# A change to a kernel

A Trainium2 kernel in Tile. Each change is traced through the code before it is run; then its result is given, and at the end why.

## The inputs

From the reference program:

~~~python
D_MODEL = 1024
BATCH = 1
SEQ = 512
DEPTH = 2
GRID_W = 64
CTX_LEN = 256
HEAD_DIM = 128
A_HEADS = 4
A_KV_HEADS = 2
B_HEADS = 4
B_KV_HEADS = 2
Q_WIDTH = (A_HEADS + B_HEADS) * HEAD_DIM
KV_WIDTH = 2 * (A_KV_HEADS + B_KV_HEADS) * HEAD_DIM
BLOCK = 128
WINDOW = 128
ROPE_THETA = 10000.0
FNET_GROUPS = 4
D_FF = 2816
CONV_W = 3
N_MOD = 6
N_ATTN_LAYERS = (DEPTH + 1) // 2
N_FOURIER_LAYERS = DEPTH // 2
EPS = 1e-6
kernel_name = "hybrid_dit_attn_fnet_convffn"
F32 = jnp.float32
_drawn_inputs = setup_inputs
def setup_inputs(seed: int = 0) -> dict:
    key = jax.random.key(seed)
    ks = jax.random.split(key, 17)
    def nrm(k, shape, scale):
        return jax.random.normal(k, shape, F32) * scale
    return {
        "x": nrm(ks[0], (BATCH, SEQ, D_MODEL), 1.0),
        "c": nrm(ks[1], (BATCH, D_MODEL), 1.0),
        "ctx": nrm(ks[2], (BATCH, CTX_LEN, D_MODEL), 1.0),
        "c_ctx": nrm(ks[3], (D_MODEL,), 1.0),
        "mod_w": nrm(ks[4], (DEPTH, D_MODEL, N_MOD * D_MODEL), 0.5 * D_MODEL ** -0.5),
        "mod_b": nrm(ks[5], (DEPTH, N_MOD * D_MODEL), 0.02),
        "norm_g": 1.0 + nrm(ks[6], (DEPTH, 4, D_MODEL), 0.02),
        "attn_w_in": nrm(ks[7], (N_ATTN_LAYERS, D_MODEL, Q_WIDTH + KV_WIDTH), D_MODEL ** -0.5),
        "attn_w_out": nrm(ks[8], (N_ATTN_LAYERS, Q_WIDTH, D_MODEL), Q_WIDTH ** -0.5),
        "q_norm_g": 1.0 + nrm(ks[9], (N_ATTN_LAYERS, HEAD_DIM), 0.02),
        "k_norm_g": 1.0 + nrm(ks[10], (N_ATTN_LAYERS, HEAD_DIM), 0.02),
        "sink": nrm(ks[11], (N_ATTN_LAYERS, B_HEADS), 0.5),
        "fourier_w_out": nrm(ks[12], (N_FOURIER_LAYERS, D_MODEL, D_MODEL), D_MODEL ** -0.5),
        "ffn_w_up": nrm(ks[13], (DEPTH, D_MODEL, 2 * D_FF), D_MODEL ** -0.5),
        "ffn_conv_w": nrm(ks[14], (DEPTH, CONV_W, 2 * D_FF), CONV_W ** -0.5),
        "ffn_conv_b": nrm(ks[15], (DEPTH, 2 * D_FF), 0.02),
        "ffn_w_down": nrm(ks[16], (DEPTH, D_FF, D_MODEL), D_FF ** -0.5),
    }
def setup_inputs(seed=0):
    import zlib
    import numpy as np
    out = dict(_drawn_inputs(seed))
    spreads = {}
    factors = {'norm_g': 3.229, 'q_norm_g': 8.0, 'k_norm_g': 8.0, 'sink': 64.0, 'ffn_conv_b': 5.395}
    for name, (base, spread) in spreads.items():
        noise = np.random.default_rng([zlib.crc32(name.encode()), seed]).standard_normal(out[name].shape)
        drawn = base * np.exp(spread * noise) if base else spread * noise
        out[name] = __import__('jax').numpy.asarray(drawn.astype(out[name].dtype))
    for name, factor in factors.items():
        out[name] = (out[name] * factor).astype(out[name].dtype)
    return out
~~~

## The kernel

This version passes the check below. Parts that the changes do not touch are left out, as marked.

~~~python
import math
from contextlib import ExitStack, contextmanager
import numpy as np
import concourse.bass as bass
import concourse.tile as tile
from concourse import mybir
from concourse._compat import with_exitstack
F32 = mybir.dt.float32
F32R = mybir.dt.float32r
BF16 = mybir.dt.bfloat16
I32 = mybir.dt.int32
AF = mybir.ActivationFunctionType
ALU = mybir.AluOpType
AX = mybir.AxisListType
PSUM = bass.MemoryType.PSUM
P = 128
D = 1024
KC = D // P
T = 512
TT = T // P
HT = T // 2
TC = 256
NK = TC + T
DFF = 2816
NF = DFF // P
GROUPS = [[(0, 8), (8, 6), (14, 8)], [(0, 4), (4, 6), (10, 6), (16, 6)]]
FIRST = 3
SUMS = [5, 7]
SEVEN = [(5, 6, 8, 10, 12, 14, 15, 17, 18, 20), (8, 9, 10, 11, 12, 13, 14, 15, 16, 17, 18, 19, 20, 21)]
GEMV = {0: (0, 5, 7), 1: (0, 2, 4, 6)}
DOWN = {8: 4, 9: 4, 10: 1, 11: 1, 12: 1, 13: 2, 14: 1, 15: 2, 16: 1, 17: 1, 18: 1, 19: 2, 20: 1, 21: 2}
NSKEW = [6, 5]
EPS = 1e-6
SCALE = P ** -0.5
NEG = -1e30
SK = 4
SW = 1
SWEEP = [3, 6]
GP = [1, 1]
BP = [4, 1]
SIDE = 16
STAT = 32
XW = 1088
CPAD, TPAD, ZPAD, UPAD = 32, 32, 32, 56
WPAD = 8
WARM = 36
HOT = [5, 5, 2]
HOT2 = [2, 2, 2]
START = ("M0 W0 R0 T0 B0 X0 W1 F00 X1 Q1 B1 M1 R1 T1 M2 F01 T2 F10 M3 F11 W2 T3 F20 Y2 M4 F21 T4 W3 F30 R2 F31 F02 F12 "
         "W4 F22 F32 M5 T5 W5 F40 F41 M6 T6 F42 W6 F50 F52 M7 T7 W7 F60 F62 F51 F61 F70 F71 F72")
FILL = [[1, 0, 1, 2, 1, 1, 1, 1],
# ... lines 52 to 58 left out
KEPT = 5
C_C, C_CC, C_MB, C_NG, C_CW, C_CB = 0, 8, 16, 112, 176, 440
C_SINK, C_ALL = 528, 532
K_ID, K_SEL, K_QD, K_ALL = 0, 128, 256, 260
@with_exitstack
def kernel_body(ctx: ExitStack, tc: tile.TileContext, a):
    nc = tc.nc
    V, S, G, PE, SY = nc.vector, nc.scalar, nc.gpsimd, nc.tensor, nc.sync
    cnt = [0]
    nbufs = {}
    def mk(pool, shape, dt=F32, tag=None, bufs=1):
        cnt[0] += 1
        n = nbufs.setdefault((id(pool), tag), (pool, bufs))[1]
        return pool.tile(shape, dt, tag=tag, name=f"{tag}_{cnt[0]}", bufs=n)
    @contextmanager
    def later(n):
        p = tc.cur_priority
        tc.cur_priority = p + n
        yield
        tc.cur_priority = p
    def f(ap):
        return ap.bitcast(F32)
    def mm3(out, ah, al, bh, bl, start, stop, skip=False):
        i = PE.matmul(out, lhsT=ah, rhs=bh, start=start, stop=False, skip_group_check=skip)
        PE.matmul(out, lhsT=ah, rhs=bl, start=False, stop=False, skip_group_check=skip)
        return i, PE.matmul(out, lhsT=al, rhs=bh, start=False, stop=stop, skip_group_check=skip)
    def follow(i, j):
        tc.add_manual_dep(i.ins, j.ins.name, mybir.DependencyInfo(
            mybir.DependencyClass.NoSync, mybir.DependencyReason.DATA), reason="order")
    fences = {}
    def fence():
        fences.clear()
        for i in nc.cur_bb.bb.instructions:
            fences[i.engine] = i.name
    def held(i):
        if i.ins.engine in fences:
            tc.add_manual_dep(i.ins, fences[i.ins.engine], mybir.DependencyInfo(
                mybir.DependencyClass.NoSync, mybir.DependencyReason.DATA), reason="fence")
    def split(h, l, src, eng=V):
        i = S.copy(out=h, in_=src), eng.tensor_tensor(out=l, in0=src, in1=f(h), op=ALU.subtract)
        for j in i:
            held(j)
    cp = ctx.enter_context(tc.tile_pool(name="cp", bufs=1))
    wp = ctx.enter_context(tc.tile_pool(name="wp", bufs=1))
    def raw(shape, src):
        t = mk(wp, shape, F32, "raw", 3)
        SY.dma_start(out=t, in_=src)
        return t
    def wpair(shape):
        if (id(wp), "wh") not in nbufs:
            mk(wp, [P, WPAD], F32, "wpad")
        return mk(wp, shape, F32R, "wh", 5), mk(wp, shape, F32R, "wl", 5)
    away = mk(ctx.enter_context(tc.tile_pool(name="dr", bufs=1, space=bass.MemoryType.DRAM)), [P, KC, T], F32, "away")
    cols = mk(cp, [P, C_ALL], F32, "cols")
    SY.dma_start(out=cols[:, :C_CW], in_=a["cols"][:, :C_CW])
    con = mk(cp, [P, K_ALL + 2], F32, "con")
    xT = mk(cp, [P, KC, T], F32, "xT")
    yT = mk(cp, [P, KC, T], F32, "yT")
    def two(tag):
        t = mk(cp, [P, KC * T + STAT], F32R, tag)
        return [t[:, o:o + KC * T].rearrange("p (k t) -> p k t", k=KC) for o in (0, STAT)]
    hh, hst = two("hh")
    ident = con[:, K_ID:K_ID + P]
    ones32 = mk(cp, [P, 32], F32, "ones32")
    hl, lst = two("hl")
    V.memset(ones32, 1.0)
    scol = cols[:, C_C:C_C + 16].rearrange("p (a b) -> p a b", a=2)
    eps = con[:, K_ALL:K_ALL + 1]
    once = con[:, K_ALL + 1:K_ALL + 2]
    V.memset(eps, EPS)
    mods = mk(cp, [P, 2, 6, KC], F32, "mods")
    der = mk(cp, [P, 2, 4, KC], F32, "der")
    def ng(l, i):
        return cols[:, C_NG + (l * 4 + i) * KC:C_NG + (l * 4 + i + 1) * KC]
    def newton(y, v, t):
        V.tensor_tensor(out=t, in0=y, in1=y, op=ALU.mult)
        V.scalar_tensor_tensor(out=t, in0=t, scalar=-0.5, in1=v, op0=ALU.mult, op1=ALU.mult)
        V.scalar_tensor_tensor(out=y, in0=t, scalar=1.5, in1=y, op0=ALU.add, op1=ALU.mult)
    def rsqrt(y, v, t):
        V.tensor_scalar(out=t.bitcast(I32), in0=v.bitcast(I32), scalar1=1, scalar2=None, op0=ALU.logical_shift_right)
        V.tensor_scalar(out=y.bitcast(I32), in0=t.bitcast(I32), scalar1=-1.0, scalar2=float(0x5F3759DF),
                        op0=ALU.mult, op1=ALU.add)
        for _ in range(3):
            newton(y, v, t)
    W4 = HT // 4
    def busy(ps, src, n):
        for _ in range(n):
            PE.matmul(ps[:32, :src.shape[1]], lhsT=ones32, rhs=src, start=True, stop=True)
    def stat_add(ps, sq, n, first, last):
        w = n // 4
        for j in range(4):
            PE.matmul(ps[32 * j:32 * j + 32, :w], lhsT=ones32, rhs=sq[:, j * w:(j + 1) * w], start=first, stop=last)
    def stat_x(ps, h, k):
        hs = halves[h]
        one = k > KC - 3
        if one or k % 2:
            sq = mk(cp, [P, T], F32, "sq", 2)
            n = 1 if one else 2
            S.activation(out=sq[:, :n * HT].rearrange("p (a b) -> p a b", a=n), in_=xT[:, k + 1 - n:k + 1, hs],
                         func=AF.Square)
            for i in range(n):
                with later(-10000 if i else 0):
                    stat_add(ps, sq[:, halves[i]], HT, i + 1 - n + k == 0, k == KC - 1)
    def rstd(ps):
        w = ps.shape[1]
        v, t, r = (mk(cp, [P, W4], F32, "st_" + c, n)[:, :w] for c, n in (("v", 2), ("t", 1), ("r", 1)))
        S.activation(out=r, in_=ps, func=AF.Abs_reciprocal_sqrt, bias=eps, scale=1.0 / D)
        V.tensor_scalar(out=v, in0=ps, scalar1=1.0 / D, scalar2=EPS, op0=ALU.mult, op1=ALU.add)
        V.tensor_tensor(out=t, in0=r, in1=r, op=ALU.mult)
        V.scalar_tensor_tensor(out=t, in0=t, scalar=-0.5, in1=v, op0=ALU.mult, op1=ALU.mult)
        V.scalar_tensor_tensor(out=v, in0=t, scalar=1.5, in1=r, op0=ALU.add, op1=ALU.mult)
        return v
    def stat_all(ps, sq, first, last):
        PE.matmul(ps[:, :HT], lhsT=ones32[:, :1].to_broadcast([P, P]), rhs=sq, start=first, stop=last)
    def rstd_all(ps):
        ps = ps[:, :HT]
        r, t, v = (mk(cp, [P, HT], F32, "md_t", 4) for _ in range(3))
        R = mk(cp, [P, HT], F32, "Rs", 3)
        S.activation(out=r, in_=ps, func=AF.Abs_reciprocal_sqrt, bias=eps, scale=1.0 / D)
        S.activation(out=v, in_=ps, func=AF.Identity, bias=eps, scale=1.0 / D)
        V.tensor_tensor(out=t, in0=r, in1=r, op=ALU.mult)
        V.scalar_tensor_tensor(out=t, in0=t, scalar=-0.5, in1=v, op0=ALU.mult, op1=ALU.mult)
        V.scalar_tensor_tensor(out=R, in0=t, scalar=1.5, in1=r, op0=ALU.add, op1=ALU.mult)
        return R
    def spread(r, pps, tag="misc"):
        Rs = mk(cp, [P, HT], F32, "Rs", 3)
        V.tensor_tensor(out=Rs.rearrange("p (j w) -> p j w", j=4), in0=r.unsqueeze(1).to_broadcast([P, 4, W4]),
                        in1=con[:, K_QD:K_QD + 4].unsqueeze(2).to_broadcast([P, 4, W4]), op=ALU.mult)
        R = mk(pps, [P, T], F32, tag, 2)
        PE.matmul(R[:, :HT], lhsT=con[:, K_SEL:K_SEL + P], rhs=Rs, start=True, stop=True)
        S.copy(out=Rs, in_=R[:, :HT])
        return Rs
    def stat_bcast(ps, pps, tag="misc"):
        return spread(rstd(ps[:, :W4]), pps, tag)
# ... lines 193 to 208 left out
    class YStat:
        def __init__(self, pool=None, direct=1, late=None):
            self.pool = pool
            self.late = late
            self.direct = direct
            self.acc = None
            self.n = [0, 0]
            self.ps = {}
            self.last = {0: [], 1: []}
        def add(self, pps, src, hs):
            sl = slice(hs[0] * HT, (hs[-1] + 1) * HT)
# ... lines 220 to 227 left out
            if self.late and hs == [1] and n >= KC - 3:
                sq = mk(self.late, [P, T], F32, "cv%d" % (n % 2), 2)
                S.activation(out=sq[:, sl], in_=src, func=AF.Square)
                self.last[1].append(sq)
                return
            if not (self.direct > 1 and n == KC - 1 and hs == [1]):
# ... lines 234 to 239 left out
            for h in hs:
                self.last[h].append(sq)
        def sums_all(self, pps, h):
            ps = mk(pps, [P, T], F32, "misc", 2)
            stat_all(ps, self.acc[:, halves[h]], True, False)
            stat_all(ps, self.last[h][0][:, halves[h]], False, True)
            return ps
        def sums(self, pps, h):
            for i, sqs in self.last.items():
                if sqs:
                    self.ps[i] = mk(pps, [P, T], F32, "misc", 2)
                    stat_add(self.ps[i], self.acc[:, halves[i]], HT, True, False)
                for sq in sqs:
                    stat_add(self.ps[i], sq[:, halves[i]], HT, False, sq is sqs[-1])
            self.last = {0: [], 1: []}
            return self.ps[h]
    def x_update(h, l, gi, R, k, eng=None):
        hs = halves[h]
        t = mk(cp, [P, HT], F32, "md_t", 4)
        m = V.scalar_tensor_tensor(out=t, in0=yT[:, k, hs], scalar=der[:, l, gi, k:k + 1], in1=R, op0=ALU.mult,
                               op1=ALU.mult)
        return m, (eng or (G if k % 2 else V)).tensor_tensor(out=xT[:, k, hs], in0=xT[:, k, hs], in1=t, op=ALU.add)
    def remod(h, am, bm, R, ks=range(KC), eng=None):
        hs = halves[h]
        mod_tiles([(hh[:, k, hs], hl[:, k, hs], xT[:, k, hs], am[:, k:k + 1], bm[:, k:k + 1]) for k in ks], R,
                  [yT[:, k, hs] for k in ks], eng)
    def boundary(ys, h, l, gi, pps, nxt=None, out=None):
        hs = halves[h]
        R = stat_bcast(ys.sums(pps, h), pps)
# ... lines 269 to 277 left out
        if nxt:
            R = stat_bcast(ps, pps)
# ... lines 280 to 282 left out
    class Plain:
        def __init__(self):
            self.acc = yT[:, 0, :]
            self.last = yT[:, KC - 1, :]
        def tiles(self, ys, h, l, gi, pps, am, urgent=False, eng=None, pe=False):
            hs = halves[h]
# ... lines 289 to 294 left out
            R = stat_bcast(ps, pps)
# ... lines 296 to 300 left out
            for k in range(KC):
                i = x_update(h, l, gi, R, k, eng)
                if urgent and k == 1:
                    follow(i[0], j)
                j = i[1]
                x = xT[:, k, hs]
# ... lines 307 to 311 left out
                else:
                    sq = mk(cp, [P, T], F32, "sq", 2)[:, :HT] if 0 < k < KC - 1 else (self.last if k else self.acc)[
                        :, hs]
                    S.activation(out=sq, in_=x, func=AF.Square)
# ... lines 316 to 319 left out
        def columns(self, h, pps):
            ps = mk(pps, [P, T], F32, "misc", 2)
            for i in range(2):
                t = 2 * h + i
                for n, s in enumerate((self.acc, self.last)):
                    PE.matmul(ps[:, 2 * i:2 * i + 2], lhsT=s[:, t * P:(t + 1) * P], rhs=ones32[:, :2], start=n == 0,
                              stop=n == 1)
            return rstd(ps[:, :4])
        def rows(self, h):
            return rstd(self.ps[:, h * W4:(h + 1) * W4])
    def derive(l, v):
        if v in (1, 4):
            V.scalar_tensor_tensor(out=der[:, l, v // 2, :], in0=mods[:, l, v, :], scalar=1.0, in1=ng(l, v // 2),
                                   op0=ALU.add, op1=ALU.mult)
        elif v in (2, 5):
            n = v // 2 + (v == 5)
            V.tensor_tensor(out=der[:, l, n, :], in0=mods[:, l, v, :], in1=ng(l, n), op=ALU.mult)
    def gemv_jobs(jobs, pps, away=None):
# ... lines 338 to 341 left out
        def load():
            if len(ws) < len(todo):
                l, v, kk = todo[len(ws)]
                src = a["mod_r"][6 * l + v - 2, kk]
                if not places:
                    ws.append(raw([P, 2, D], src))
                    return
                ws.append(places[len(ws) % 2])
                SY.dma_start(out=ws[-1], in_=src)
        if places:
# ... lines 352 to 377 left out
    def gemv_pair(l, v, pps, xp):
        w = [mk(xp.first, [P, D], F32, n, 4) for n in ("xh", "xl")]
        def load(kk):
            for i in range(2):
                SY.dma_start(out=w[i], in_=a["mod_r"][6 * l + v - 2, kk][:, i, :])
# ... lines 383 to 397 left out
    def gemv_end(l, v, acc, pps):
        ps = mk(pps, [P, T], F32, "misc", 2)
        for j in range(4):
            PE.matmul(ps[32 * j:32 * j + 32, :256], lhsT=ones32, rhs=acc[:, j * 256:(j + 1) * 256], start=True,
                      stop=True)
        rs = acc
        S.copy(out=rs[:, :256], in_=ps[:, :256])
        yield
        gemv_out(l, v, rs, pps)
    def gemv_out(l, v, rs, pps, tag="misc"):
        tp = mk(pps, [P, T], F32, tag, nbufs[id(pps), tag][1])
        for b in range(2):
            PE.transpose(out=tp[:, b * P:(b + 1) * P], in_=rs[:, b * P:(b + 1) * P], identity=ident)
        mo = C_MB + l * 48 + v * KC
        V.tensor_tensor(out=mods[:, l, v, :].rearrange("p (j b) -> p j b", b=2),
                        in0=tp[:, :256].rearrange("p (b j r) -> p j b r", b=2, r=32)[:, :, :, 0],
                        in1=cols[:, mo:mo + KC].rearrange("p (j b) -> p j b", b=2), op=ALU.add)
        derive(l, v)
    def gemv_early(jobs, places, accs, pps):
        ws = {}
        def load(n):
            if n < KC * len(jobs):
                (l, v), k = jobs[n // KC], n % KC
                ws[n] = places[n % len(places)]()
                SY.dma_start(out=ws[n], in_=a["mod_r"][6 * l + v - 2, k // 2][:, k % 2, :])
# ... lines 423 to 429 left out
        for n in range(KC * len(jobs)):
# ... lines 431 to 438 left out
            if k == KC - 1:
                ends.append(gemv_end(*jobs[n // KC], acc, pps))
            elif k in (1, 3):
                for e in ends:
# ... lines 443 to 447 left out
    def gemv_pe(pps):
        ps = mk(pps, [P, T], F32, "gm", 1)
        w = {}
        for k in range(KC):
            w[k] = raw([P, 2048], a["mod_p"][k])
            if k % 2:
                m = []
                for c in (k, k - 1):
                    for q in range(4):
                        with later(-10000 if m else 0):
                            m.append(PE.matmul(ps[32 * q:32 * q + 32, :], lhsT=spad[:, c, :],
                                               rhs=w[c][:, q * T:(q + 1) * T], start=c == 1, stop=c == KC - 2))
                        if c < k:
                            follow(m[-1], m[q])
            yield
        rs = mk(cp, [P, T], F32, "sq", 2)
# ... lines 464 to 467 left out
        V.tensor_tensor(out=mods[:, 0, 4:6, :].rearrange("p v k -> p (v k)").rearrange("p (j b) -> p j b", b=4),
                        in0=tp.rearrange("p (b j r) -> p j b r", b=4, r=32)[:, :, :, 0],
                        in1=cols[:, C_MB + 32:C_MB + 48].rearrange("p (j b) -> p j b", b=4), op=ALU.add)
# ... lines 471 to 473 left out
    def pump(it, n=1):
        for _ in range(n):
            next(it, None)
    def out_weights(u, xp):
        r = raw([P, KC, 256], a["w_out"][u])
        ws = []
        for i in range(2):
            wh, wl = (xp.weights if u >= 2 else wpair)([P, KC, P])
            split(wh, wl, r[:, :, i * P:(i + 1) * P])
            ws.append([(wh[:, k, :], wl[:, k, :]) for k in range(KC)])
        return ws
    with ExitStack() as es:
        ap = es.enter_context(tc.tile_pool(name="ap", bufs=1, reuse_waits="tile"))
        Q = yT.rearrange("p a b -> p (a b)").rearrange("p (t d) -> p t d", d=D)
        K = mk(ap, [P, 6, T], F32, "K")
# ... lines 489 to 498 left out
        def keys(kv, parts):
            b0 = 0
            for pt, n in parts:
                for b in range(n):
                    PE.transpose(out=pt[:, b * P:(b + 1) * P], in_=K[:, b0 + b, kv * P:(kv + 1) * P], identity=ident)
                split(kh[:, b0 * P:(b0 + n) * P], kl[:, b0 * P:(b0 + n) * P], pt[:, :n * P])
                b0 += n
        def values(kv):
            vh, vl = wpair([P, 6, P])
            split(vh, vl, Vv[:, :, kv * P:(kv + 1) * P])
            return vh, vl
        with ExitStack() as e1:
            pj = e1.enter_context(tc.tile_pool(name="pj", bufs=1, reuse_waits="tile"))
            pps = e1.enter_context(tc.tile_pool(name="pps", bufs=1, space=PSUM, reuse_waits="tile"))
# ... lines 513 to 517 left out
            def load_mod(c):
                if c == KC - 1:
                    for i in range(2):
                        SY.dma_start(out=tails[i], in_=a["mod_s"][c, :, 4 * i:4 * i + 4, :])
                    return
                if hold[c] is None:
                    hold[c] = raw([P, KC, 256], a["mod_s"][c])
                else:
                    SY.dma_start(out=hold[c], in_=a["mod_s"][c])
            kva = {}
            def load_kva(c):
                kva[c] = raw([P, 2, T], a["w_kva"][c])
            def load_x(o):
                for k in range(0, KC, 4):
                    SY.dma_start(out=xT[:, k:k + 4, halves[o]], in_=a["xT"][:, o, k:k + 4, :])
# ... lines 533 to 559 left out
            def mod_tile(c):
                w = [tails[k // 4][:, k % 4, :] if c == KC - 1 else hold[c][:, k, :] for k in range(KC)]
                ps = mk(pps, [P, T], F32, "misc", 2)
                for k in range(KC):
                    j = k % 4
                    PE.matmul(ps[32 * j:32 * j + 32, :256], lhsT=spad[:, k, :], rhs=w[k], start=k < 4,
                              stop=k >= 4)
                rs = mk(cp, [P, T], F32, "sq", 2)[:, :256]
                S.copy(out=rs, in_=ps[:, :256])
                mps[c] = ps, rs
            def mod_turn(c):
                ps, rs = mps.pop(c)
                for b in range(2):
                    PE.transpose(out=ps[:, (b + 2) * P:(b + 3) * P], in_=rs[:, b * P:(b + 1) * P], identity=ident)
                md = modc[:, c, :, :]
                V.reduce_sum(out=md, in_=ps[:, 256:].rearrange("p (b j r) -> p b r j", b=2, r=32)[:, :, 0:2, :],
                             axis=AX.X)
                V.tensor_tensor(out=md, in0=md, in1=cols[:, C_MB:C_MB + 16].rearrange("p (v k) -> p k v", v=2)[
                    :, c, :].unsqueeze(2).to_broadcast([P, 2, 2]), op=ALU.add)
                V.tensor_scalar(out=derc[:, c, :], in0=md[:, 1, :], scalar1=1.0, scalar2=ng(0, 0)[:, c:c + 1],
                                op0=ALU.add, op1=ALU.mult)
            sqx = mk(pj, [P, 6, HT], F32, "sqx")
            nsq = [0]
            def x_sums(src, n, eng=V, hot=0, ps=None, ks=range(KC)):
                if ps is None:
                    ps = mk(pps, [P, T], F32, "mm", 6)
                for k in ks:
                    sq = sqx[:, nsq[0] % 6, :]
                    nsq[0] += 1
                    if k % 2:
                        eng.tensor_tensor(out=sq[:, :n], in0=src[:, k, :], in1=src[:, k, :], op=ALU.mult)
                    else:
                        i = S.activation(out=sq[:, :n], in_=src[:, k, :], func=AF.Square)
                        if nsq[0] == 1:
                            follow(i, ahead)
                    stat_add(ps, sq, n, k == 0, k == KC - 1)
                busy(warm, sq[:, :n], hot)
# ... lines 597 to 630 left out
            def weights(c):
                if c % 2 == 0:
                    kw[c // 2] = wpair([P, 2, T])
                wh, wl = kw[c // 2]
                split(wh[:, c % 2, :], wl[:, c % 2, :], kva[c // 2][:, c % 2, :])
            ps0 = x_sums(xT[:, :, halves[0]], HT, V, HOT[0])
            def sums(i):
                ks = range(4 * i, 4 * i + 4)
                Rs[1] = x_sums(xT[:, :, halves[1]], HT, ps=Rs.get(1), ks=ks)
            def bcast(i, ps):
                Rs[i] = stat_bcast(ps, pps)
# ... lines 642 to 658 left out
            for s in START.split():
# ... lines 660 to 662 left out
                if pe:
                    if done is not None:
                        tc.add_manual_dep(pe[0], done, mybir.DependencyInfo(
                            mybir.DependencyClass.NoSync, mybir.DependencyReason.DATA), reason="order")
                    done = pe[-1].name
            S.activation(out=once, in_=modc[:, KC - 1, 0, 0:1], func=AF.Exp, scale=0.0)
            SY.dma_start(out=rope, in_=a["rope"])
            gqk = mk(cp, [P, HT], F32, "Rs", 3)
            SY.dma_start(out=gqk, in_=a["gqk"])
            mask = mk(cp, [P, HT], F32, "md_t", 4).rearrange("p (a b) -> p a b", a=2)
            SY.dma_start(out=mask, in_=a["mask"])
            V.tensor_copy(out=maskb, in_=mask)
            yf = yT.rearrange("p a b -> p (a b)").rearrange("p (n d) -> p n d", d=D)
            ce = []
            def context_place(i):
                if not ce:
                    ce.append(mk(pj, [P, KC, TC], F32, "cT").rearrange("p a b -> p (a b)").rearrange(
                        "p (n d) -> p n d", d=D))
                return ce[0][:, i, :]
            gate = gemv_early([(0, 2), (0, 3)], [lambda i=i: yf[:, i, :] for i in range(3)] + [
                lambda i=i: context_place(i) for i in range(2)],
                [yf[:, 3, :], sqx[:, 0:4, :].rearrange("p a b -> p (a b)")], pps)
            pump(gate)
            V.tensor_copy(out=identb, in_=ident)
            def roped(dst, src, t0, gcol, stats=None, last=G, first=False):
                n = src.shape[1]
                eng = V if gcol is None else last
                if stats is not None:
                    sq = mk(cp, [P, T], F32, "sq", 2)[:, :n * 256]
                    S.activation(out=sq.rearrange("p (t c) -> p t c", c=256), in_=src, func=AF.Square)
                if gcol is not None:
                    g = mk(cp, [P, T], F32, "sq", 2).rearrange("p (t c) -> p t c", t=2)[:, :n, :]
                    V.tensor_tensor(out=g.rearrange("p t (h d) -> p (t h) d", d=P),
                                    in0=src.rearrange("p t (h d) -> p (t h) d", d=P),
                                    in1=gqk[:, gcol:gcol + P].unsqueeze(1).to_broadcast([P, 2 * n, P]), op=ALU.mult)
                    src = g
                if stats is not None and not first:
                    V.reduce_sum(out=stats, in_=sq.rearrange("p (a d) -> p a d", d=P), axis=AX.X)
                t2 = mk(cp, [P, T], F32, "sq", 2).rearrange("p (t c) -> p t c", t=2)[:, :n, :]
                sv = src.rearrange("p t (h s d) -> p t h s d", s=2, d=64)
                tv = t2.rearrange("p t (h s d) -> p t h s d", s=2, d=64)
                for s in range(2):
                    eng.tensor_tensor(out=tv[:, :, :, s, :], in0=sv[:, :, :, 1 - s, :],
                                    in1=rope[:, 1, t0:t0 + n, s * 64:(s + 1) * 64].unsqueeze(2).to_broadcast(
                                        [P, n, 2, 64]), op=ALU.mult)
                d4 = dst.rearrange("p t (h d) -> p t h d", d=P)
                V.tensor_tensor(out=d4, in0=src.rearrange("p t (h d) -> p t h d", d=P),
                                in1=rope[:, 0, t0:t0 + n, :].unsqueeze(2).to_broadcast([P, n, 2, P]), op=ALU.mult)
                last.tensor_tensor(out=dst, in0=dst, in1=t2, op=ALU.add)
                if first:
                    V.reduce_sum(out=stats, in_=sq.rearrange("p (a d) -> p a d", d=P), axis=AX.X)
            kst = mk(pj, [P, 6, 2], F32, "kst")
            krs = mk(pj, [P, 12], F32, "krs")
            ktm = mk(pj, [P, 12], F32, "ktm")
            def k_out(dst, src, t0, is_ctx):
                if is_ctx:
                    S.copy(out=dst, in_=src)
                else:
                    roped(dst, src, t0, None)
            for ps, (sh, sl, t, b) in zip(acc, tiles):
                S.copy(out=Vv[:, b, 0:256], in_=ps[:, 256:512])
                src = ps[:, 0:256].unsqueeze(1)
                dst = K[:, b:b + 1, 0:256]
                if sh is ch:
                    sq = mk(cp, [P, T], F32, "sq", 2)[:, :256]
                    S.activation(out=sq, in_=src[:, 0, :], func=AF.Square)
                    V.tensor_tensor(out=dst.rearrange("p t (h d) -> p (t h) d", d=P),
                                    in0=src.rearrange("p t (h d) -> p (t h) d", d=P),
                                    in1=gqk[:, P:2 * P].unsqueeze(1).to_broadcast([P, 2, P]), op=ALU.mult)
                    V.reduce_sum(out=kst[:, b, :], in_=sq.rearrange("p (a d) -> p a d", d=P), axis=AX.X)
                else:
                    roped(dst, src, t, P, kst[:, b, :])
            kv = kst.rearrange("p a b -> p (a b)")
            V.tensor_scalar(out=kv, in0=kv, scalar1=1.0 / P, scalar2=EPS, op0=ALU.mult, op1=ALU.add)
            rsqrt(krs, kv, ktm)
            for b in range(6):
                for h in range(2):
                    sl_ = K[:, b, h * P:(h + 1) * P]
                    G.tensor_scalar(out=sl_, in0=sl_, scalar1=krs[:, 2 * b + h:2 * b + h + 1], scalar2=0.0,
                                    op0=ALU.mult, op1=ALU.add)
            def group_weights(g):
                r = raw([P, KC, 256], a["w_in"][g])
                out = []
                for i in range(2):
                    wh, wl = wpair([P, 4, 256])
                    split(wh, wl, r[:, 4 * i:4 * i + 4, :])
                    out.append((wh, wl))
                return out
            def project(ps, ws, sh, sl, t0):
                for i in range(2):
                    tk = slice((t0 + i) * P, (t0 + i + 1) * P)
                    for k in range(KC):
                        wh, wl = ws[k // 4]
                        mm3(ps[:, i, :], sh[:, k, tk], sl[:, k, tk], wh[:, k % 4, :], wl[:, k % 4, :], k == 0,
                            k == KC - 1)
                        if k % 2:
                            yield
            def q_out(qi, t0, ps):
                dst = Q[:, t0:t0 + 2, qi * 256:(qi + 1) * 256]
                if qi < 2:
                    first = qi == 0 and t0 == 2
                    with later(-10000 if first else 0):
                        roped(dst, ps, t0, 0, qst[:, qi, t0:t0 + 2, :].rearrange("p a b -> p (a b)"), V, first)
                else:
                    roped(dst, ps, t0, None)
                if qi < 2 and t0:
                    q, r = (v[:, qi, :, :].rearrange("p t h -> p (t h)") for v in (qst, qrs))
                    V.tensor_scalar(out=q, in0=q, scalar1=1.0 / P, scalar2=EPS, op0=ALU.mult, op1=ALU.add)
                    rsqrt(r, q, qtm)
                    V.tensor_scalar(out=qsc[:, 2 * qi:2 * qi + 2, :].rearrange("p h t -> p t h"),
                                    in0=qrs[:, qi, :, :], scalar1=SCALE, scalar2=None, op0=ALU.mult)
            blocks = [(hst, lst, 0, 2), (hst, lst, 2, 4), (ch, cl, 0, 0)]
            for g, kind in enumerate(["kb", "vb", "qa"]):
                ws = group_weights(g)
                if g == 2:
                    v_kv = []
                if g == 2:
                    w_q = group_weights(3)
                for sh, sl, t0, kb in (blocks if kind[0] != "q" else blocks[:2]):
# ... lines 782 to 790 left out
                    else:
                        if t0 == 0:
                            keys(0, [(mk(pps, [P, T], F32, "misc", 2), n) for n in (2, 4)])
                        else:
                            v_kv.append(values(0))
                        q_out(0, t0, ps)
            def queries(pps, ws):
                for qi in range(1, 4):
                    ws = ws or group_weights(qi + 2)
                    for t0 in (0, 2):
                        ps = mk(pps, [P, 2, 256], F32, "gm", 1)
                        yield from project(ps, ws, hst, lst, t0)
                        q_out(qi, t0, ps)
                    ws = None
        with ExitStack() as e2:
            at = e2.enter_context(tc.tile_pool(name="at", bufs=1, reuse_waits="tile"))
            aps = e2.enter_context(tc.tile_pool(name="aps", bufs=1, space=PSUM, reuse_waits="tile"))
# ... lines 808 to 824 left out
            def kept(head):
                return Q[:, :, head * P:(head + 1) * P], [v[:, head, :].rearrange("p (t d) -> p t d", d=P)
                                                          for v in (hh, hl)]
            def pv(head, Ps, vh, vl):
# ... lines 829 to 831 left out
                def turn(kt):
# ... lines 833 to 845 left out
                    tl[kt] = mk(at, [P, T], F32R, "tl", 2)
                    split(th[kt][:, c], tl[kt][:, c], pt[:, c])
                turn(0)
                turn(1)
# ... lines 850 to 859 left out
                else:
                    split(hh[:, head, :], hl[:, head, :], po)
                yield
            V.tensor_scalar(out=nsink, in0=cols[:, C_SINK:C_SINK + 4], scalar1=-1.0, scalar2=None, op0=ALU.mult)
            pend = iter(())
            def queries_t(head):
                qh = mk(at, [P, T], F32R, "qh", 1)
                ql = mk(at, [P, T], F32R, "ql", 1)
                pt = mk(aps, [P, T], F32, "PT", 2)
                for j in range(TT):
                    PE.transpose(out=pt[:, j * P:(j + 1) * P], in_=Q[:, j, head * P:(head + 1) * P],
                                 identity=ident)
                with later(-10000):
                    split(qh, ql, pt)
                return qh, ql
            qh, ql = queries_t(0)
            pump(rest, 12)
            for head in range(8):
# ... lines 878 to 883 left out
                for j in range(TT):
# ... lines 885 to 894 left out
                    else:
# ... lines 896 to 907 left out
                        reg, n = ps[:, 256:512 + nl], TC + nl
                    V.reduce_max(out=mx[:, 0:1], in_=reg, axis=AX.X)
                    if is_a:
                        sc = qsc[:, head, j:j + 1]
# ... lines 912 to 924 left out
                    G.tensor_scalar(out=pr[:, :n], in0=pr[:, :n], scalar1=mx[:, 4:5], scalar2=0.0,
                                    op0=ALU.mult, op1=ALU.add)
                    Ps.append(pr)
                    if j == 3 and head < 7:
                        if head % 2:
# ... lines 930 to 933 left out
                    if head % 2 and j == 1:
                        v_kv.append(values(kv + 1) if kv < 3 else None)
                    for i in range(2):
                        pump(pend)
                        pump(rest if head < 6 else gem0, FILL[head][2 * j + i])
                    i = 4 * (head - 6) + j
                    if 0 <= i < KEPT:
                        src, (dh, dl) = kept(i)
                        split(dh, dl, src, G)
                if head == 5:
                    pump(rest, 1000)
# ... lines 945 to 959 left out
    fx = ctx.enter_context(tc.tile_pool(name="fx", bufs=1, reuse_waits="tile"))
    pps = ctx.enter_context(tc.tile_pool(name="fps", bufs=1, space=PSUM, reuse_waits="tile"))
    n0 = (der[:, 0, 2, :], mods[:, 0, 3, :])
    n1 = (der[:, 1, 0, :], mods[:, 1, 0, :])
    n2 = (der[:, 1, 2, :], mods[:, 1, 3, :])
    def y_mm(pps, wts, movs, hs, last=True, ps=None):
        n = len(wts) - 1
        if ps is None:
            ps = mk(pps, [P, T], F32, "mm", 6)
            first = 0
        else:
            first = n
        sl = slice(hs[0] * HT, (hs[-1] + 1) * HT)
        m = []
        for h in hs:
            s = halves[h]
            for i in range(first, n + last):
                (wh, wl), (bh, bl) = wts[i], movs[i]
                m.append(mm3(ps[:, s], wh, wl, bh[:, s], bl[:, s], i == 0 and h == hs[0], i == n, len(hs) > 1))
        if first == 0 and len(hs) > 1:
            follow(m[len(m) // 2][0], m[0][0])
        return ps, sl
    def beside(pool, shape, tag):
        n, m = shape[1:]
        return mk(pool, [P, XW], F32R, tag, 4)[:, SIDE:SIDE + n * m].rearrange("p (a b) -> p a b", b=m)
    class Pairs:
        def __init__(self, es):
            self.first = es.enter_context(tc.tile_pool(name="x0", bufs=1, reuse_waits="tile"))
        def rest(self, es):
            self.pool = es.enter_context(tc.tile_pool(name="xp", bufs=1, reuse_waits="tile"))
            return self
        def pair(self, shape):
            return mk(self.first, shape, F32R, "xh", 4), mk(self.first, shape, F32R, "xl", 4)
        def spare(self, shape):
            return mk(self.pool, shape, F32R, "zh", 4), mk(self.pool, shape, F32R, "zl", 4)
        def weights(self, shape):
            return [beside(self.first, shape, n) for n in ("xh", "xl")]
        def spare_weights(self, shape):
            n, m = shape[1:]
            o = SIDE if n * m + SIDE <= 1024 else 0
            return [mk(self.pool, [P, 1024], F32R, t, 4)[:, o:o + n * m].rearrange("p (a b) -> p a b", b=m)
                    for t in ("zh", "zl")]
    def up_weights(l, pairs, fis, eng=V):
        for fi in fis:
            r = raw([P, 2, KC, P], a["w_up"][l, fi])
            for i in range(2):
                wh, wl = pairs([P, KC, P])
                split(wh, wl, r[:, i, :, :], eng)
                yield [(wh[:, k, :], wl[:, k, :]) for k in range(KC)]
    def up_weights_dma(l, pairs, fis):
        ws = [(pairs([P, KC, P]), a["w_up"][l, fi][:, i]) for fi in fis for i in range(2)]
        for (wh, wl), src in ws:
            G.dma_start(out=wh, in_=src)
        yield
        for i, ((wh, wl), src) in enumerate(ws):
            if i:
                G.dma_start(out=ws[i - 1][0][1], in_=ws[i - 1][1], accum_op=ALU.add)
            last = [j.name for j in nc.cur_bb.bb.instructions if j.engine == mybir.EngineType.Activation][-1]
            j = S.activation(out=wl, in_=f(wh), func=AF.Copy, scale=-1.0)
            tc.add_manual_dep(j.ins, last, mybir.DependencyInfo(
# ... lines 1020 to 1023 left out
    KH = KC // 2
    def blocks_of(v):
        return [[v[:, c * KH:(c + 1) * KH, h] for h in halves] for c in range(2)]
    def seven_inputs(xp):
# ... lines 1028 to 1035 left out
        for n, src in (("5", b11), ("6", b22), ("4", b21), ("7", b12)):
            b[n] = xp.spare([P, KH, HT])
            split(*b[n], src)
        return b
    def seven_weights(l, fi):
# ... lines 1041 to 1049 left out
        for names, src in (("1", a4[:, 0:1]), ("57", s[:, 0:2]), ("63", s[:, 2:4]), ("24", a4[:, 1::2])):
            wh, wl = wpair([P, len(names), KH, P])
            split(wh, wl, src)
            for i, n in enumerate(names):
                w[n] = wh[:, i], wl[:, i]
        return w
    def seven_products(l, fi, pps, bs):
# ... lines 1057 to 1060 left out
        def product(n, ps, h):
            (wh, wl), (bh, bl) = w[n], bs[n]
            new = id(ps) not in begun
            m = []
            for k in range(KH):
                m += mm3(ps[:, halves[h]], wh[:, k, :], wl[:, k, :], bh[:, k, :], bl[:, k, :], new and k == 0,
                         k == KH - 1, True)
            if new:
                begun[id(ps)] = m[-1]
            else:
                follow(m[0], begun[id(ps)])
        product("1", y, 1)
        S.copy(out=xs[:, :HT], in_=y[:, HT:])
# ... lines 1074 to 1080 left out
        V.tensor_tensor(out=x, in0=x, in1=xs, op=ALU.add)
        product("7", y, 1)
        S.copy(out=ys[:, :HT], in_=y[:, HT:])
        V.tensor_tensor(out=y, in0=y, in1=ys, op=ALU.add)
        return x, y
    def out_proj(xp, ys, ws):
        O = [(hh[:, k, :], hl[:, k, :]) for k in range(KC)]
        def part(d, hs):
            ps, sl = y_mm(pps, ws[d], O, hs)
            S.copy(out=yT[:, d, sl], in_=ps[:, sl])
            ys.add(pps, yT[:, d, sl], hs)
# ... lines 1092 to 1107 left out
    def ffn(l, xp, ready, pre, mid, gem, plain=None):
# ... lines 1109 to 1111 left out
        H = [(hh[:, k, :], hl[:, k, :]) for k in range(KC)]
        def up_mm(ps, w, sl):
            return [mm3(ps[:, sl], wh, wl, bh[:, sl], bl[:, sl], k == 0, k == KC - 1)
                    for k, ((wh, wl), (bh, bl)) in enumerate(zip(w, H))]
# ... lines 1116 to 1137 left out
        def gated(fi, cg, cv, f0):
            S.activation(out=cg, in_=cg, func=AF.Silu)
            V.tensor_tensor(out=cv, in0=cg, in1=cv, op=ALU.mult)
            if (fi - f0) % 2 == 0:
                gs["t"] = places.pop(0) if l and (f0 == 0 or f0 == 10 and fi < 14) else xp.pair([P, 2, T])
            gh, gl = (t[:, (fi - f0) % 2, :] for t in gs["t"])
            split(gh, gl, cv)
            gs[fi] = (gh, gl)
        def down_part(gi, w, g_, d, hs, ps=None, end=False):
            ps, sl = y_mm(pps, w, g_, hs, True, ps)
            if gi == 0:
                S.copy(out=yT[:, d, sl], in_=ps[:, sl])
            else:
                V.tensor_tensor(out=yT[:, d, sl], in0=yT[:, d, sl], in1=ps[:, sl], op=ALU.add)
            if end:
                ys.add(pps, yT[:, d, sl], hs)
        def down_weights(gi, nch, d, pairs):
            r = raw([P, nch, P], a["w_down%d%d" % (l, gi)][d])
            wh, wl = pairs([P, nch, P])
            split(wh, wl, r)
            return [(wh[:, c, :], wl[:, c, :]) for c in range(nch)]
        def down_tiles(gi, nch, g_):
            yield
            for d in range(KC):
                down_part(gi, down_weights(gi, nch, d, wpair), g_, d, [0, 1])
                pump(gem, d in GEMV.get(gi, ()))
                yield
        first = []
        def begin(us):
            for u in us:
                fi, i = divmod(u, 2)
                if u >= len(ready):
                    ready.extend(up_weights(l, xp.weights if u >= 4 and l == 0 else wpair, [fi]))
                first.append((fi, i, ready[u], mk(pps, [P, T], F32, "mm", 6) if plain is None or u < skew else None))
        def sweep(us, sl, ks=range(KC)):
            for k in ks:
                bh, bl = H[k]
                for u in us:
                    w, ps = first[u][2:]
                    mm3(ps[:, sl], w[k][0], w[k][1], bh[:, sl], bl[:, sl], k == 0, k == KC - 1)
# ... lines 1178 to 1184 left out
        else:
# ... lines 1186 to 1205 left out
            R = [plain.rows(0), None]
# ... lines 1207 to 1233 left out
        ncw = mk(cp, [P, 3, NF], F32, "ncw")
        V.tensor_scalar(out=ncw, in0=cols[:, C_CW + l * 132:C_CW + (l + 1) * 132].rearrange("p (t f) -> p t f", t=3)[
            :, :, NF:], scalar1=-1.0, scalar2=None, op0=ALU.mult)
# ... lines 1237 to 1266 left out
            def part(d, hs, ps=None):
                down_part(gi, ws[d], g_, d, hs, ps, end)
            def weights(d):
                ws[d] = down_weights(gi, nch, d, xp.spare_weights if end and 4 <= d < 7 else wpair)
# ... lines 1271 to 1293 left out
    def fourier_early(n):
        r = mk(wp, [P, n, 4, 2, P], F32, "raw", 3)
        for d in range(n):
            SY.dma_start(out=r[:, d], in_=a["w_f"][d])
        for d in range(n):
            wh, wl = wpair([P, 2, 4, P])
            for i, op in enumerate((ALU.add, ALU.subtract)):
                pm = mk(pps, [P, T], F32, "mm", 6).rearrange("p (g c) -> p g c", g=4)
                V.tensor_tensor(out=pm, in0=r[:, d, :, i, :], in1=r[:, d, :, 1 - i, :], op=op)
                split(wh[:, i], wl[:, i], pm)
            w_f.append((wh, wl))
    w_f = []
    def between(y):
        fourier_early(2)
        pump(plain.tiles(y, 0, 0, 3, pps, n1[0], False, V), 6)
# ... lines 1309 to 1315 left out
    with ExitStack() as es:
        up = es.enter_context(tc.tile_pool(name="up", bufs=1, reuse_waits="tile", side="right"))
        M1 = 258
        B = [mk(up, [P, 4, 256], F32R, "B%d" % i) for i in range(2)]
        A = [mk(up, [P, 4, 320], F32R, "A%d" % i)[:, :, :M1] for i in range(2)]
        N = [mk(up, [4, 320], F32R, "N%d" % i)[:, :M1] for i in range(2)]
        mk(up, [P, UPAD], F32, "upad")
        wk = es.enter_context(tc.tile_pool(name="wk", bufs=1, reuse_waits="tile", side="right"))
        zs = ExitStack()
        zp = zs.enter_context(tc.tile_pool(name="zp", bufs=1, reuse_waits="tile"))
# ... lines 1326 to 1328 left out
        Z = [mk(zp, [P, TT, 4, 256], F32R, "Z%d" % i) for i in range(2)]
# ... lines 1330 to 1353 left out
        def tables(h, r=None):
            if h == 0:
                for (th, tl), src in ((ct, lc), (st, ls)):
                    split(th[:, 0:2, :], tl[:, 0:2, :], src[:, 0:2, :], G)
                return
            for i in range(2):
                t = 2 * h + i
                rc = r[:, 2 * i:2 * i + 1]
                for (th, tl), src in ((ct, lc), (st, ls)):
                    S.activation(out=th[:, t, :], in_=src[:, t, :], func=AF.Copy, scale=rc)
                    V.scalar_tensor_tensor(out=tl[:, t, :], in0=src[:, t, :], scalar=rc, in1=f(th[:, t, :]),
                                           op0=ALU.mult, op1=ALU.subtract)
# ... lines 1366 to 1379 left out
        sums, ends = {}, {}
        def over_tokens(key, i, lhs, tab, ts, last=True):
            n = tab[0].shape[2]
            m = lhs[0].shape[2]
# ... lines 1384 to 1393 left out
            return ps
        def cosines(key, dst, lhs, ts, b):
            ps = over_tokens(key, 0, lhs, ct, ts)
            if ts[-1] == TT - 1:
                V.tensor_tensor(out=ps[:, 0:1], in0=ps[:, 0:1], in1=b, op=ALU.add)
                split(dst[0], dst[1], ps)
        def group(g, ts):
            cosines(g, [v[:, g, :] for v in A], [z[:, :, g, 0:P] for z in Z], ts, fb[:, g:g + 1])
            ps = over_tokens((g // 2,), g % 2, [z[:, :, g, P:] for z in Z], st, ts, g % 2 == 1)
            if ts[-1] == TT - 1 and g % 2:
                split(B[0][:, g - 1:g + 1, :], B[1][:, g - 1:g + 1, :],
                      sums[g // 2,].rearrange("p (a b) -> p a b", a=2))
        def fourier_weights(d):
            r = raw([P, 4, 2, P], a["w_f"][d])
            pm = (yT[:, 6:8, :] if d in (3, 5) else mk(cp, [P, 2, T], F32, "gacc")).rearrange(
                "p a (g c) -> p a g c", g=4)
            held(V.tensor_tensor(out=pm[:, 0, :, :], in0=r[:, :, 0, :], in1=r[:, :, 1, :], op=ALU.add))
            held(V.tensor_tensor(out=pm[:, 1, :, :], in0=r[:, :, 1, :], in1=r[:, :, 0, :], op=ALU.subtract))
            wh, wl = wpair([P, 2, 4, P])
            split(wh, wl, pm)
            return wh, wl
# ... lines 1415 to 1475 left out
    with ExitStack() as es:
# ... lines 1477 to 1487 left out
        R = rstd_all(ys.sums_all(pps, 1))
# ... lines 1489 to 1522 left out
    def colv(v):
        return np.asarray(v).reshape(-1, P).T
# ... lines 1525 to 1529 left out
    def chan(v):
        return v.T.reshape(KC, P, -1).transpose(1, 0, 2)
    w_in = i["attn_w_in"][0]
    hp = np.concatenate([perm, P + perm])
    def rows(cidx):
        return w_in[:, cidx].reshape(KC, P, -1)
# ... lines 1536 to 1557 left out
def kernel(**inputs):
# ... lines 1559 to 1564 left out
    for n, v in arrays.items():
        a[n[3:]] = nc.dram_tensor(n, v.shape, mybir.dt.from_np(v.dtype), kind="ExternalInput").ap()
    a["out"] = nc.dram_tensor("out_xT", (P, KC, T), F32, kind="ExternalOutput").ap()
# ... lines 1568 to 1573 left out
~~~

## The check

Each version is built for the chip and then run in the instruction-level simulator with its race detector on. The run must end, and the outputs must be finite and agree with the reference within bounds. A version can fail by a data race, a semaphore race, a deadlock, NaN or inf, wrong values, a read of memory that it has not written, or a refusal by the build. The simulator fills memory that was never written with NaN and refuses most reads of bytes that still belong to an earlier tile. Tile gives a tile its slot at its first write; tiles of one tag take their slots in the order in which the code first writes them, while other ready work may be reordered; a deadlock over slots is found when the kernel is built. The race detector takes semaphore waits and drains, with what follows from them, as order. Queue order serves between TensorE's matmuls and transposes, except in the row-tile case below; on another engine it does not order a compute instruction's write after an earlier compute instruction's read, whatever the distance. It also counts as data races, when nothing orders them, two engines on one PSUM bank and 32-partition quadrant, reads included; two matmuls from different row tiles of one tiling mode into one bank and quadrant; and two Pool instructions in which different Q7 cores both read or both write the same 16 partitions, the cores being counted from each operand's start partition. A wait on an engine's compute instruction covers its earlier compute instructions. Most reads of SBUF or PSUM bytes last written under another tensor's name are refused, padding included.

## Change 1, to the kernel above

~~~diff
--- before.py
+++ after.py
@@ -98,6 +98,7 @@
         i = S.copy(out=h, in_=src), eng.tensor_tensor(out=l, in0=src, in1=f(h), op=ALU.subtract)
         for j in i:
             held(j)
+        return i
     cp = ctx.enter_context(tc.tile_pool(name="cp", bufs=1))
     wp = ctx.enter_context(tc.tile_pool(name="wp", bufs=1))
     def raw(shape, src):
@@ -698,7 +699,7 @@
                     src = g
                 if stats is not None and not first:
                     V.reduce_sum(out=stats, in_=sq.rearrange("p (a d) -> p a d", d=P), axis=AX.X)
-                t2 = mk(cp, [P, T], F32, "sq", 2).rearrange("p (t c) -> p t c", t=2)[:, :n, :]
+                t2 = sqx[:, 4:6, :] if first else mk(cp, [P, T], F32, "sq", 2).rearrange("p (t c) -> p t c", t=2)[:, :n, :]
                 sv = src.rearrange("p t (h s d) -> p t h s d", s=2, d=64)
                 tv = t2.rearrange("p t (h s d) -> p t h s d", s=2, d=64)
                 for s in range(2):
@@ -708,9 +709,11 @@
                 d4 = dst.rearrange("p t (h d) -> p t h d", d=P)
                 V.tensor_tensor(out=d4, in0=src.rearrange("p t (h d) -> p t h d", d=P),
                                 in1=rope[:, 0, t0:t0 + n, :].unsqueeze(2).to_broadcast([P, n, 2, P]), op=ALU.mult)
-                last.tensor_tensor(out=dst, in0=dst, in1=t2, op=ALU.add)
+                end = last.tensor_tensor(out=dst, in0=dst, in1=t2, op=ALU.add)
                 if first:
-                    V.reduce_sum(out=stats, in_=sq.rearrange("p (a d) -> p a d", d=P), axis=AX.X)
+                    follow(V.reduce_sum(out=stats, in_=sq.rearrange("p (a d) -> p a d", d=P), axis=AX.X), end)
+                    behind.append(end)
+            behind = []
             kst = mk(pj, [P, 6, 2], F32, "kst")
             krs = mk(pj, [P, 12], F32, "krs")
             ktm = mk(pj, [P, 12], F32, "ktm")
@@ -745,7 +748,9 @@
                 out = []
                 for i in range(2):
                     wh, wl = wpair([P, 4, 256])
-                    split(wh, wl, r[:, 4 * i:4 * i + 4, :])
+                    j = split(wh, wl, r[:, 4 * i:4 * i + 4, :])[1]
+                    if behind:
+                        follow(j, behind[0])
                     out.append((wh, wl))
                 return out
             def project(ps, ws, sh, sl, t0):
~~~

### Trace

1. The hunks, in order.
 - `split` now returns its tuple `i` (ScalarE copy, subtract on `eng`).
 - `roped`: with `first` true, `t2` is `sqx[:, 4:6, :]` (pool `pj`) instead of a third `sq` tile (2 slots).
 - `roped`: the final add is named `end`. The `first` reduce gets `follow(reduce, end)`, and `end` goes into `behind`. `behind = []` follows the definition.
 - `group_weights`: element 1 of `split` is taken as `j`; if `behind` is non-empty, `follow(j, behind[0])`.
 No semaphore, PSUM bank or new allocation is written.

2. When is `first` true? `q_out` sets `first = qi == 0 and t0 == 2`. The qa loop walks `blocks[:2]`, so t0 is 0, then 2, with `q_out(0, t0, ps)`. Trip t0=0 gives false and trip t0=2 gives true. `queries` runs qi from 1 to 3, so it is always false there. The K calls pass no `first`. The branch is therefore taken exactly once, inside the `e1` block where `pj` is open. The later calls, made after `pj` has closed, never evaluate `sqx`.

3. Shapes. `sqx` is `[P, 6, HT]` with HT=256, so `4:6` gives [128, 2, 256], elements 1024 to 1535 of 1536. In `q_out`, `dst` is `Q[:, t0:t0 + 2, ...]` and n=2. The view `p t (h s d)` with s=2, d=64 gives h=2. Each write `tv[:, :, :, s, :]` is [128, 2, 2, 64], equal to `sv` and the rope broadcast. The conditional binds looser than the subscripts, so `[:, :n, :]` belongs to the else arm only; with n=2 the first arm needs none. The add reads `t2` as [128, 2, 256], the same shape as `dst`. All operands are fp32 SBUF on VectorE starting at partition 0, which is legal.

4. Does the add read unwritten bytes or bytes under another name? The s=0 write covers d 0..63 of each head and s=1 the rest; together they fill all 512 elements under the name `sqx`. That happens before `end` reads them, so every byte read is fresh.

5. Who else holds `sqx[:, 4:6]`? Squares from `x_sums` go to `nsq[0] % 6`, slots 4 and 5 included: written by ScalarE or VectorE and read by TensorE in `stat_add` and `busy`. Those are earlier in the code. Tile records the accesses of this one tile and draws a wait for the VectorE write after the TensorE reads. The gate's accumulator in `sqx` is `sqx[:, 0:4, :]`, elements 0 to 1023, disjoint from 1024 upward. Parts of `x_sums` and `gemv_early` are left out, but any use there goes through the same named tile and would be tracked. This is a tracked reuse, not an untracked alias.

6. Lifetime: could `at` tiles land on `sqx` while `end` still reads it? The release depends on all accessors, now including the two VectorE writes and `end`. A later owner of those bytes waits for `end`. `end` needs the projection of t0=2, `rope`, `gqk` and `dst`, all earlier than `e2`. That wait points backwards in code, and nothing listed for `end` waits on an `at` tile, so it likely closes no cycle.

7. The sharp question is the two `sq` slots. With `first`, the code makes `sq`, then `g`. Before the change, `t2` was a third tile and had to wait for a slot, perhaps that of `sq`, whose reader, the `first` reduce, is written after it; the scheduler could issue the reduce early. Now `follow` forces reduce after `end`, and `end` needs `t2`. Had `t2` stayed in tag `sq`, then t2 waits for the slot of `sq` (or of `g`, itself read by the multiplies), the slot for the reduce, the reduce for `end`, `end` for `t2`: a cycle. The first arm takes `t2` out of the tag, so the chain is `sq`, `g` in two slots, multiplies, `end`, reduce, release. It closes with `t2 = sqx[:, 4:6, :] if first`.

8. Do `sq` and `g` get their slots? They need the tiles of q_out(0, 0) to go. In that call the reduce is emitted before `t2`, and its `end` follows without any manual edge. The next `sq` users after the `first` call are later in code and wait on the reduce or on readers of `g`; nothing upstream of `end` waits on them, because tiles of one tag are first written in code order.

9. Engine and direction of the edges. `follow(i, j)` puts i behind j, NoSync. For `first`, `last` is passed as `V`, so `end` and the reduce are both VectorE and `end` is traced first. The edge carries no data: the reduce reads `sq` and writes `qst`, while `end` touches Q and `sqx`. The data waits, ScalarE square to reduce and reduce to the `tensor_scalar` on `qst`, remain Tile's. Nothing leans on the NoSync edge for safety, which matters since the Trainium skill (VectorE, the DRAIN section) says a same-engine read after write is not made safe by the queue alone.

10. The edge in `group_weights`. For g=0, 1, 2 and `group_weights(3)`, `behind` is empty: all are called before q_out(0, 2). In `queries`, qi=1 can take the ws given; qi=2 and 3 call `group_weights(4)` and `(5)`, two splits each, with `behind[0]` set. `split` defaults to `eng=V`, so `[1]` is a VectorE instruction with `.ins`, same engine as `end`. The index is right: element 0 would be ScalarE.

11. Can holding those subtracts stall `end`? They hold `raw` (3) and `wh`/`wl` (5) slots longer. `end` depends on group 2's weights and PSUM, whose raw and pair tiles precede them in code and take slots first. With those slots taken first, the edge closes no cycle even though q_out's instructions carry `later(-10000)`.

12. Names: `behind` is assigned before the qa loop calls `roped`, and `sqx` before `roped` is defined. Other callers of `split` discard the result or star-expand only its arguments. Space does not grow; one `sq` allocation disappears.

13. Weighing: the riskiest new access is the VectorE write of `sqx[:, 4:6, :]`, closed by its being the same tracked tile, disjoint from `sqx[:, 0:4, :]`, and live in `pj`. The riskiest edge is reduce behind `end`, closed by moving `t2` out of tag `sq`. Left-out lines leave a small remainder. The forecast is that this version will pass.

Verdict before the run: it passes the check (chance of passing: 91 in 100).

### Result

The version passed the check.

## Why change 1 passed

A near version deadlocked:

~~~text
DeadlockException: Deadlock detected!
Tile ncw_1261_9560 (needed by I-9561, InstTensorScalarPtr from kernel.py::1240) is waiting for a slot of tag 'ncw' of pool 'cp' (bufs=1); all of that tag's slots are held by ncw_625_4113.
Tile raw_421_2673 (needed by I-2674, InstDMACopy from kernel.py::106) is waiting for a slot of tag 'raw' of pool 'wp' (bufs=3); all of that tag's slots are held by raw_196_1577, raw_293_2043, raw_411_2630.
Tile sq_175_1367 (needed by I-1368, InstTensorTensor from kernel.py::706) is waiting for a slot of tag 'sq' of pool 'cp' (bufs=2); all of that tag's slots are held by sq_173_1363, sq_174_1365.
[cut]
~~~

From that version to this one:

~~~diff
--- before.py
+++ after.py
@@ -700,5 +700,5 @@
                 if stats is not None and not first:
                     V.reduce_sum(out=stats, in_=sq.rearrange("p (a d) -> p a d", d=P), axis=AX.X)
-                t2 = mk(cp, [P, T], F32, "sq", 2).rearrange("p (t c) -> p t c", t=2)[:, :n, :]
+                t2 = sqx[:, 4:6, :] if first else mk(cp, [P, T], F32, "sq", 2).rearrange("p (t c) -> p t c", t=2)[:, :n, :]
                 sv = src.rearrange("p t (h s d) -> p t h s d", s=2, d=64)
                 tv = t2.rearrange("p t (h s d) -> p t h s d", s=2, d=64)
~~~

The weak place is the two `sq` slots. In the one call with `first` true (`qi == 0 and t0 == 2`), `sq` and `g` fill both. The new `follow(V.reduce_sum(...), end)` puts the last reader of `sq` behind the add `end`, and `end` reads `t2`. If `t2` also needed an `sq` slot, it would need one that only the reduce (for `sq`) or the multiplies and reads of `g` can free. The multiply into `t2` itself reads `g`, so neither slot could come free first.

The near version kept `t2` in the tag. Its message shows this: `sq_175_1367` waits for a slot of `sq` (bufs=2), held by `sq_173_1363` and `sq_174_1365`. Line 706 is the multiply into `t2`, and the consecutive tile numbers 173, 174 and 175 match the order `sq`, `g`, `t2` in `roped`. The `raw` and `ncw` lines are likely later work stuck behind it. `t2 = sqx[:, 4:6, :] if first else ...` takes `t2` out of the tag. It then uses elements 1024 to 1535 per partition of a live `pj` tile, beside the gate's `sqx[:, 0:4, :]`, written in full before `end` reads them.

That a slot is given at the first write comes from the check's description; that it stays held until the tile's last reader fits the holders which the message names. In the kernel before the change the reduce stood after the add with no edge, so it could be issued early and free `sq`.

The trace in hindsight. The forecast was right. Step 7 decided it: it built the cycle of `sq`, `g`, `t2`, `end` and the reduce, and named the conditional as the line that breaks it, which the near version's message confirms. Step 5 rested partly on left-out lines of `x_sums` and `gemv_early`, and step 10 on the left-out call that hands `w_q` to `queries`. The result settles for this build and simulator that the reuse of `sqx[:, 4:6, :]` is ordered and that the edges from `behind` close no cycle. The trace named no second fault. A run on a chip: not run.

To carry over. When an ordering edge moves the last reader of a pooled tile behind a later instruction, count that tile together with the tiles of the tag that must be held at the same time before the later instruction can run (here `sq`, `g` and `t2`, three against two slots). If they exceed `bufs`, one of them must live elsewhere, or the edge or `bufs` must change.
